# A change to a kernel

A Trainium2 kernel in raw Bass for eight cores. Each change is traced through the code before it is run; then its result is given, and at the end why.

## The inputs

From the reference program:

~~~python
D_MODEL = 1024
BATCH = 16
SEQ = 4096
DEPTH = 1
GRID_W = 64
CTX_LEN = 256
POOL_WIDTH = 512
POOL_WINDOWS = (2, 4, 8, 16)
POOL_GROUPS = len(POOL_WINDOWS)
POOL_GC = POOL_WIDTH // POOL_GROUPS
N_HEADS = 16
N_KV_HEADS = 4
GROUP = N_HEADS // N_KV_HEADS
HEAD_DIM = 64
ATTN_WIDTH = N_HEADS * HEAD_DIM
KV_WIDTH = N_KV_HEADS * HEAD_DIM
WINDOW = 128
Q_BLOCK = 128
ROPE_BASE = 10000.0
ROPE_AXIS_DIM = HEAD_DIM // 2
EPS = 1e-6
NEG_INF = -1e30
SPLITS = (POOL_WIDTH, POOL_WIDTH, ATTN_WIDTH, KV_WIDTH, KV_WIDTH, ATTN_WIDTH, 2 * D_MODEL)
IN_WIDTH = POOL_WIDTH * 2 + ATTN_WIDTH * 2 + KV_WIDTH * 2 + 2 * D_MODEL
K_OFF = 2 * POOL_WIDTH + ATTN_WIDTH
V_OFF = K_OFF + KV_WIDTH
kernel_name = "hybrid_pool_window_gqa_dit_block"
def setup_inputs(seed: int = 0) -> dict:
    key = jax.random.key(seed)
    ks = jax.random.split(key, 16)
    f32 = jnp.float32
    nrm = lambda k, shp, s: jax.random.normal(k, shp, f32) * s
    return {
        "x": nrm(ks[0], (BATCH, SEQ, D_MODEL), 1.0),
        "c": nrm(ks[1], (BATCH, D_MODEL), 1.0),
        "ctx": nrm(ks[2], (BATCH, CTX_LEN, D_MODEL), 1.0),
        "c_ctx": nrm(ks[3], (D_MODEL,), 1.0),
        "w_mod": nrm(ks[4], (DEPTH, D_MODEL, 3 * D_MODEL), 0.5 * D_MODEL ** -0.5),
        "b_mod": nrm(ks[5], (DEPTH, 3 * D_MODEL), 0.02),
        "norm_pre_g": 1.0 + nrm(ks[6], (DEPTH, D_MODEL), 0.05),
        "norm_post_g": 1.0 + nrm(ks[7], (DEPTH, D_MODEL), 0.05),
        "w_in": nrm(ks[8], (DEPTH, D_MODEL, IN_WIDTH), D_MODEL ** -0.5),
        "pool_w": nrm(ks[9], (DEPTH, POOL_GROUPS, POOL_GC, POOL_GC), POOL_GC ** -0.5),
        "pool_scale": 0.5 + nrm(ks[10], (DEPTH, POOL_WIDTH), 0.1),
        "sink": nrm(ks[11], (DEPTH, N_HEADS), 0.5),
        "w_branch_a": nrm(ks[12], (DEPTH, POOL_WIDTH, D_MODEL), POOL_WIDTH ** -0.5),
        "w_branch_b": nrm(ks[13], (DEPTH, ATTN_WIDTH, D_MODEL), ATTN_WIDTH ** -0.5),
        "w_out": nrm(ks[14], (DEPTH, D_MODEL, D_MODEL), D_MODEL ** -0.5),
    }
~~~

## The kernel

This version passes the check below. Parts that the changes do not touch are left out, as marked.

~~~python
import numpy as np
from contextlib import ExitStack
import concourse.bass as bass
import concourse.mybir as mybir
from concourse.ap import AP
from concourse.bass_utils import run_bass_kernel_spmd
F32 = mybir.dt.float32
BF16 = mybir.dt.bfloat16
AF = mybir.ActivationFunctionType
ALU = mybir.AluOpType
D = 1024
NCORES = 8
BPC = 2
CTX = 256
EPS = 1e-6
BIG = 3.0e38
NWB = 11
POOL_WINDOWS = (2, 4, 8, 16)
ENGINES = ("pe", "act", "dve", "pool", "sp")
class Buf:
    __slots__ = ("name", "last_w", "readers", "excl", "touch")
    def __init__(self, name, excl=False):
        self.name = name
        self.last_w = None
        self.readers = []
        self.touch = 0
        self.excl = excl
class Tracker:
    def __init__(self):
        self.ops = {e: [] for e in ENGINES}
        self.count = {}
        self.known = {e: {} for e in ENGINES}
        self.snap = {}
        self.opn = 0
    def _need(self, eng, ev, waits):
        if ev is None:
            return
        key, val = ev
        if eng == "pe" and key == "pe":
            return
        if self.known[eng].get(key, 0) >= val:
            return
        if val > self.count.get(key, 0):
            raise RuntimeError(f"pending event {ev} needed by {eng}")
        waits[key] = max(waits.get(key, 0), val)
    def _apply_waits(self, eng, waits):
        kn = self.known[eng]
        for key, val in waits.items():
            if kn.get(key, 0) < val:
                kn[key] = val
            sn = self.snap.get((key, val))
            if sn:
                for k2, v2 in sn.items():
                    if kn.get(k2, 0) < v2:
                        kn[k2] = v2
    def emit(self, eng, fn, reads=(), writes=(), inc=True, dma_sem=None):
# ... lines 57 to 92 left out
    def barrier(self):
        allv = dict(self.count)
        for eng in ENGINES:
            waits = {}
            for key, val in allv.items():
                if val > 0 and self.known[eng].get(key, 0) < val:
                    if eng == "pe" and key == "pe":
                        continue
                    waits[key] = val
            self._apply_waits(eng, waits)
            if waits:
                self.ops[eng].append((sorted(waits.items()), None, None))
    def final_wait(self, eng, keys):
        waits = {k: self.count[k] for k in keys if self.count.get(k, 0) > 0}
        self._apply_waits(eng, waits)
        self.ops[eng].append((sorted(waits.items()), None, None))
    def replay_engine(self, eng, eobj, sems):
        for waits, fn, incspec in self.ops[eng]:
            for key, val in waits:
                eobj.wait_ge(sems[key], val)
            if fn is None:
                continue
            ins = fn(eobj)
            if incspec is not None:
                ins.then_inc(sems[incspec[0]], incspec[1])
def rope_tables(L):
    nt = L // 128
    t = np.arange(L)
    freqs = (10000.0 ** (-np.arange(16, dtype=np.float64) / 16.0)).astype(np.float32)
    out = np.zeros((128, 2, L), np.float64)
    for a, pos in enumerate((t // 64, t % 64)):
        ang = (freqs[:, None] * pos.astype(np.float32)[None, :]).astype(np.float32).astype(np.float64)
        for g in range(4):
            out[32 * g + 16 * a:32 * g + 16 * a + 16, 0] = np.cos(ang)
            out[32 * g + 16 * a:32 * g + 16 * a + 16, 1] = np.sin(ang)
    return np.ascontiguousarray(out.reshape(128, 2, nt, 128).transpose(2, 0, 1, 3).reshape(nt, 128, 256).astype(np.float32))
def edge_tables():
    out = np.ones((2, 4, 8), np.float64)
    for g, w in enumerate(POOL_WINDOWS):
        h = w // 2
        for c in range(8):
            if c < h:
                out[0, g, c] = w / (c + h)
            back = 8 - c
            if back < h:
                out[1, g, c] = w / (back + h)
    return np.ascontiguousarray(np.broadcast_to(out.reshape(1, 64), (128, 64)).astype(np.float32))
def mask_tables():
    kk = np.arange(128)[:, None]
    qq = np.arange(128)[None, :]
    m = np.zeros((128, 2, 128), np.float32)
    m[:, 0, :] = np.where(qq <= kk, BIG, 0.0)
    m[:, 1, :] = np.where(kk <= qq, BIG, 0.0)
    return m.reshape(128, 256)
def build_program(L, STOP=0):
    NT = L // 128
    nc = bass.Bass("TRN2", target_bir_lowering=False, dynamic_dma_scratch_size=2048)
    def din(name, shape):
        return nc.dram_tensor(name, list(shape), F32, kind="ExternalInput").ap()
    x_d = din("x", [BPC, L, D])
    ctx_d = din("ctx", [BPC, CTX, D])
# ... lines 154 to 170 left out
    y_d = nc.dram_tensor("y", [BPC, L, D], F32, kind="ExternalOutput").ap()
    ggs_d = nc.dram_tensor("gg_scr", [BPC, D], F32, kind="ExternalOutput").ap()
    tr = Tracker()
    E = tr.emit
    es = ExitStack()
    semkeys = list(ENGINES)
    def pstep(t):
        return t[:].ap[0][0]
    def view(t, off, dims):
        a = t[:]
        return AP(a.tensor, a.offset + off, [[a.ap[0][0], 128]] + [list(d) for d in dims])
    def pview(t, p0, pn, off, dims):
        a = t[p0:p0 + pn]
        return AP(a.tensor, a.offset + off, [[a.ap[0][0], pn]] + [list(d) for d in dims])
    with es:
        def view2(t):
            a = t[:].bitcast(BF16)
            return AP(a.tensor, a.offset, [list(a.ap[0]), [1024, 8], [1, 1024]])
        def sb(name, shape, dt, stack=es):
            return stack.enter_context(nc.sbuf_tensor("s_" + name, list(shape), dt))
        W = sb("W", [128, NWB, 8, 512], BF16)
# ... lines 192 to 199 left out
        gs = sb("gs", [128, 32], F32)
        sh = sb("sh", [128, 32], F32)
        gg = sb("gg", [128, D], F32)
        esink = sb("esink", [128, 16], F32)
        NR = 4
        NH = 4
        NS = 4
# ... lines 207 to 212 left out
        hT = [sb(f"hT{i}", [128, 8, 128], BF16) for i in range(NH)]
# ... lines 214 to 218 left out
        XW = NR * 128 + 16
# ... lines 220 to 226 left out
        PT = sb("PT", [128, 5, 4, 512], BF16)
# ... lines 228 to 234 left out
        NPB = 8
        pbank = [es.enter_context(nc.psum_tensor(f"pb{i}", [128, 512], F32)) for i in range(NPB)]
        pbuf = [Buf(f"pb{i}", excl=True) for i in range(NPB)]
        def _lru(bufs):
            i = min(range(len(bufs)), key=lambda j: bufs[j].touch)
            tr.opn += 1
            bufs[i].touch = tr.opn
            return i
        def next_bank():
            i = _lru(pbuf)
            return pbank[i], pbuf[i]
        B = {}
        def bf(name):
            if name not in B:
                B[name] = Buf(name)
            return B[name]
        dma_sems = []
        def dsem(name):
            if name not in dma_sems:
                dma_sems.append(name)
            return name
        E("pool", lambda e: e.memset(mh[:], -0.5), writes=[bf("mh")])
        def ld(dst_ap, src_ap, bname):
            s_ = dsem("d_" + bname)
            E("sp", lambda e: e.dma_start(out=dst_ap, in_=src_ap), writes=[bf(bname)], dma_sem=s_)
        tmp_off = [0]
        def early(n):
            a = tmp_off[0]
            tmp_off[0] += n
            return xr[:, a:a + n]
        sinkb, cT, sc, mT, bmodT, gpreT = [early(n) for n in (16, 32, 32, 64, 24, 8)]
        brow = [ub[0:4, :], pview(sA, 0, 4, 0, [[1, 512]])]
        q1f = qT[1][0:4].bitcast(F32)
# ... lines 268 to 270 left out
        EARLY = [bf(n) for n in ("sinkb", "cT", "sc", "mT", "bmodT", "gpreT", "grow0")]
        def make_ident(t, n, nm):
            E("pool", lambda e: e.memset(t[:], 0.0), writes=[bf(nm)])
            E("pool", lambda e: e.affine_select(out=t[:], in_=t[:], pattern=[[-1, n]], compare_op=ALU.not_equal,
                                                fill=1.0, base=0, channel_multiplier=1),
              reads=[bf(nm)], writes=[bf(nm)])
        make_ident(ident4, 4, "ident4")
        make_ident(ident, 128, "ident")
        def f32_blocks(t, off):
            a = t[:].bitcast(F32)
            return AP(a.tensor, a.offset + off, [list(a.ap[0]), [1, 4096]])
        def f32_at(t, off, k, n):
            a = t[:].bitcast(F32)
            return AP(a.tensor, a.offset + off + k * 512, [list(a.ap[0]), [1, n]])
        wm_home = {0: (wmf[0], None), 1: (wmf[1], None), 2: (W, 7), 3: (W, 9), 4: (wmf[0], None), 5: (wmf[1], None)}
        def wm_bufs(blk):
            return [bf(f"wmf{blk % 2}")] if wm_home[blk][1] is None else [bf(f"W{wm_home[blk][1] + i}") for i in range(2)]
        def wm_rhs(blk, k):
            t, b0 = wm_home[blk]
            return t[:, k, :] if b0 is None else f32_at(t, b0 * 2048, k, 512)
        def load_wmod(blk, q):
            t, b0 = wm_home[blk]
            dst = view(t, 0, [[1, 4096]]) if b0 is None else f32_blocks(t, b0 * 2048)
            E(q, lambda e: e.dma_start(out=dst, in_=wmod_d[blk]), writes=wm_bufs(blk), dma_sem=dsem(f"d_wm{blk}"))
        def load_cast(dst, src, bname, reads=(), also=()):
            E("pool", lambda e: e.dma_start(out=dst, in_=src), reads=reads, writes=[bf(bname)] + list(also), dma_sem=dsem("d_c" + bname))
        def load_w(blk, reads=()):
            load_cast(view(W, blk * 4096, [[1, 4096]]), win_d[blk], f"W{blk}", reads=reads)
        def flat2(t):
            a = t[:].bitcast(BF16)
            return AP(a.tensor, a.offset, [list(a.ap[0]), [1, 8192]])
        def mod_mm(blk):
            pg, pgb = next_bank()
            for k in range(8):
                E("pe", lambda e, k=k: e.matmul(out=pg[0:4, :], lhsT=sc[:, k * 4:(k + 1) * 4], rhs=wm_rhs(blk, k),
                                                start=(k == 0), stop=(k == 7)),
                  reads=wm_bufs(blk) + [bf("sc")], writes=[pgb], inc=(k == 7))
            return pg, pgb
        def mod_row(blk, pg, pgb):
            mr, mrb = scr[blk % 2][0:4, :], bf(f"scr{blk % 2}")
            E("dve", lambda e: e.tensor_copy(out=mr, in_=pg[0:4, :]), reads=[pgb], writes=[mrb])
        def mod_fin(blk):
            mr, mrb = scr[blk % 2][0:4, :], bf(f"scr{blk % 2}")
            psA, psAb = next_bank()
            for cc in range(4):
                ch = blk * 4 + cc
                E("pe", lambda e, cc=cc, ch=ch: e.matmul(out=psA[:, ch * 4:(ch + 1) * 4], lhsT=mr[:, cc * 128:(cc + 1) * 128],
                                                         rhs=ident4[:], start=True, stop=True),
                  reads=[mrb, bf("ident4")], writes=[psAb], inc=(cc == 3))
            E("dve", lambda e: e.tensor_tensor(out=view(mT, blk * 16, [[4, 4], [1, 4]]), in0=view(psA, blk * 16, [[4, 4], [1, 4]]),
                                               in1=view(bmodT, blk * 4, [[1, 4], [0, 4]]), op=ALU.add),
              reads=[psAb, bf("bmodT")], writes=[bf("mT")])
        def gate_block(h):
            pg, pgb = mod_mm(4 + h)
            s, sb_ = next_scr()
            E("dve", lambda e: e.tensor_tensor(out=s[0:4, :], in0=pg[0:4, :], in1=brow[h], op=ALU.add), reads=[pgb, browb[h]], writes=[sb_])
            E("dve", lambda e: e.scalar_tensor_tensor(out=s[0:4, :], in0=s[0:4, :], scalar=32.0, in1=grow[h], op0=ALU.mult, op1=ALU.mult),
              reads=[sb_] + growb[h], writes=[sb_])
            E("sp", lambda e: e.dma_start(out=ggs_d[:, h * 512:(h + 1) * 512], in_=s[0:BPC, :]), reads=[sb_], writes=[bf(f"ggs{h}")],
              dma_sem=dsem(f"d_ggs{h}"))
        ld(cT, cT_d, "cT")
        load_wmod(0, "sp")
        load_wmod(1, "sp")
        ld(bmodT, bmodT_d, "bmodT")
        load_wmod(2, "sp")
        E("act", lambda e: e.activation(out=sc, in_=cT, func=AF.Tanh, scale=0.5), reads=[bf("cT")], writes=[bf("sc")])
        E("dve", lambda e: e.scalar_tensor_tensor(out=sc, in0=sc, scalar=1.0, in1=cT, op0=ALU.add, op1=ALU.mult),
          reads=[bf("sc"), bf("cT")], writes=[bf("sc")])
        E("dve", lambda e: e.tensor_scalar_mul(out=sc, in0=sc, scalar1=0.5), reads=[bf("sc")], writes=[bf("sc")])
        def mod_end():
            E("dve", lambda e: e.tensor_copy(out=sh[:], in_=mT[:, 0:32]), reads=[bf("mT")], writes=[bf("sh")])
            E("dve", lambda e: e.scalar_tensor_tensor(out=view(gs, 0, [[4, 8], [1, 4]]), in0=view(mT, 32, [[4, 8], [1, 4]]), scalar=1.0,
                                                      in1=view(gpreT, 0, [[1, 8], [0, 4]]), op0=ALU.add, op1=ALU.mult),
              reads=[bf("mT"), bf("gpreT")], writes=[bf("gs")])
            E("dve", lambda e: e.tensor_scalar_mul(out=gs[:], in0=gs[:], scalar1=32.0), reads=[bf("gs")], writes=[bf("gs")])
        def weights_a():
            load_w(0, reads=[bf("W7")])
            load_cast(view(PT, 0, [[1, 4096]]), wxa_d, "wxaT")
            load_w(2)
            load_w(3)
        def weights_b():
            load_wmod(4, "pool")
            load_wmod(5, "pool")
            load_w(4)
            load_w(5)
            load_w(6)
            load_cast(view(maskb, 0, [[1, 256]]), mask_d, "maskb")
        def weights_c():
            load_w(7)
            load_cast(view(Wa, 0, [[1, 4096]]), wa_d, "Wa", also=[bf("st2"), bf("st3")])
            load_w(8)
        def weights_d():
            load_cast(flat2(wmf[0]), wb_d, "wmf0")
            load_w(9)
            load_w(10)
            load_cast(flat2(wmf[1]), wout_d, "wmf1")
        def load_gg(b):
            E("sp", lambda e: e.dma_start(out=gg[:], in_=ggs_d[b:b + 1, :].partition_broadcast(128)),
              reads=[bf("ggs0"), bf("ggs1")], writes=[bf("gg")], dma_sem=dsem("d_gg"))
        TT = BPC * NT
        c_eps1 = float(D * EPS)
        c_eps2 = float(D * 16.0 * EPS)
        scr_n = [0]
        def next_scr():
            j = scr_n[0] % NS
            scr_n[0] += 1
            return scr[j], bf(f"scr{j}")
        def make_wp():
            for g in range(4):
                E("dve", lambda e, g=g: e.scalar_tensor_tensor(out=mg[:, g * 128:(g + 1) * 128], in0=scr[3][:, g * 128:(g + 1) * 128],
                                                               scalar=-1.0 / POOL_WINDOWS[g], in1=scr[2][:, g * 128:(g + 1) * 128],
                                                               op0=ALU.mult, op1=ALU.mult),
                  reads=[bf("scr2"), bf("scr3")], writes=[bf("Wp")])
        def fold_pool():
            for k in range(8):
                pb, pbb = next_bank()
                for g in range(4):
                    E("pe", lambda e, k=k, g=g, pb=pb: e.matmul(out=pb[:, g * 128:(g + 1) * 128], lhsT=view(PT, g * 1024 + k * 128, [[1, 128]]),
                                                                rhs=mg[:, g * 128:(g + 1) * 128], start=True, stop=True),
                      reads=[bf("wxaT"), bf("Wp")], writes=[pbb], inc=(g == 3))
                if k % 2 == 0:
                    E("act", lambda e, k=k, pb=pb: e.activation(out=W[:, 1, k, :], in_=pb[:, :], func=AF.Copy), reads=[pbb], writes=[bf("W1")])
                else:
                    E("dve", lambda e, k=k, pb=pb: e.tensor_copy(out=W[:, 1, k, :], in_=pb[:, :]), reads=[pbb], writes=[bf("W1b")])
        for j in range(NR):
# ... lines 396 to 400 left out
        def load_item(kind, j):
            slot = loads_n[0] % 2
            loads_n[0] += 1
            src = ctx_d[j // 2, (j % 2) * 128:(j % 2 + 1) * 128, :] if kind == "ctx" else x_d[j // NT, (j % NT) * 128:(j % NT + 1) * 128, :]
            E("sp", lambda e: e.dma_start(out=xs_[slot][:], in_=src), writes=[bf(f"xt{slot}")], dma_sem=dsem(f"d_x{slot}"))
        def load_rope(t):
            E("sp", lambda e: e.dma_start(out=view(ropet, 0, [[1, 256]]), in_=rope_d[t % NT]), writes=[bf("ropet")], dma_sem=dsem("d_rope"))
        def norm_src():
            slot = norms_n[0] % 2
            return xs_[slot][:], bf(f"xt{slot}")
        def norm_sq(src=None):
            xt, xb = src or norm_src()
            E("act", lambda e: e.activation(out=xsb[:], in_=xt, func=AF.Square, accum_out=small[:, 0:1]),
              reads=[xb], writes=[bf("xsb"), bf("ss")])
        def norm_rs():
            E("dve", lambda e: e.tensor_scalar_add(out=small[:, 1:2], in0=small[:, 0:1], scalar1=c_eps1), reads=[bf("ss")], writes=[bf("ssb")])
            E("pool", lambda e: e.tensor_tensor(out=small[:, 2:3], in0=small[:, 1:2], in1=mh[:], op=ALU.pow),
              reads=[bf("ssb"), bf("mh")], writes=[bf("rstd")])
        def norm_sc(src=None):
            xt, xb = src or norm_src()
            if src is None:
                norms_n[0] += 1
            E("act", lambda e: e.activation(out=xsb[:], in_=xt, func=AF.Copy, scale=small[:, 2:3]),
              reads=[xb, bf("rstd")], writes=[bf("xsb")])
        def norm_front(src=None):
            norm_sq(src)
            norm_rs()
            norm_sc(src)
        STAGE = [(PT, 2048, "st0"), (PT, 3072, "st1"), (Wa, 0, "st2"), (Wa, 1024, "st3")]
        def staged(i):
            t, off, nm = STAGE[i]
            a = t[:].bitcast(F32)
            return AP(a.tensor, a.offset + off, [list(a.ap[0]), [1, D]]), bf(nm)
        def load_staged(i, src, reads=()):
            dst, b_ = staged(i)
            E("sp", lambda e: e.dma_start(out=dst, in_=src), reads=reads, writes=[b_], dma_sem=dsem(f"d_st{i}"))
        def yb_bufs(k):
            return [bf(f"yb{k // 2}_{2 * (k % 2) + r}") for r in range(2)]
        FRONT = 3
        ALL_YB = [b for k in range(8) for b in yb_bufs(k)]
        def turn(dst, src, rd, wr, sem):
            E("sp", lambda e: e.dma_start(out=dst, in_=src, transpose=True), reads=rd, writes=wr, dma_sem=dsem(sem))
        def turn_pe(src, rds, ks=range(8)):
            pb, pbb = next_bank()
            tp = pb[:].bitcast(BF16)
            for k in ks:
                E("pe", lambda e, k=k: e.transpose(out=tp[:, k * 128:(k + 1) * 128], in_=src[:, k * 128:(k + 1) * 128], identity=ident[:]),
                  reads=rds[k] + [bf("ident")], writes=[pbb], inc=(k == ks[-1]))
            return tp, pbb
        def norm_mod(dst, nm, j, src=None, srcb=None, also=False, ks=range(8)):
            for k in ks:
                E("dve", lambda e, k=k: e.tensor_scalar(out=dst[:, k, :], in0=(dst[:, k, :] if src is None else src[:, k * 128:(k + 1) * 128]),
                                                        scalar1=gs[:, k * 4 + j:k * 4 + j + 1], scalar2=sh[:, k * 4 + j:k * 4 + j + 1],
                                                        op0=ALU.mult, op1=ALU.add),
                  reads=[bf(f"{nm}_{k}") if src is None else srcb, bf("gs"), bf("sh")], writes=[bf(f"{nm}_{k}")] + (also(k) if also else []))
        def turn_lat(t):
            if t > FRONT:
                turn(hT[t % NH][:], xsb[:], [bf("xsb")], [bf(f"hT{t % NH}_{k}") for k in range(8)], f"d_thT{t % NH}")
        turned = {}
        def mod_lat(t, ks=range(8)):
            if t > FRONT:
                norm_mod(hT[t % NH], f"hT{t % NH}", t // NT, ks=ks)
            else:
                if t not in turned:
                    turned[t] = turn_pe(xsb, [[bf("xsb")]] * 8)
                norm_mod(hT[t % NH], f"hT{t % NH}", t // NT, *turned[t], ks=ks)
        CT = [(hTc, "hTc"), (ybT[:], "ybTc")]
        def ct_also(j, k=None):
            if j:
                return [bf("ybT")]
            return ALL_YB if k is None else yb_bufs(k)
        def turn_front(dst, names, also=()):
            tp, tpb = turn_pe(xsb, [[bf("xsb")]] * 8)
            flat = AP(dst.tensor, dst.offset, [list(dst.ap[0]), [1, D]])
            E("act", lambda e: e.activation(out=flat, in_=tp, func=AF.Copy), reads=[tpb], writes=[bf(n) for n in names] + list(also))
        def turn_ctx(j):
            h, hn = CT[j]
            turn_front(h, [f"{hn}_{k}" for k in range(8)], ct_also(j))
        def mod_ctx(j):
            h, hn = CT[j]
            norm_mod(h, hn, 2, also=lambda k: ct_also(j, k))
        def tok_cols(pb, pbb, h, hn, wblk, c0, n, last=True, also=()):
            for k in range(8):
                E("pe", lambda e, k=k: e.matmul(out=pb[:, c0:c0 + n], lhsT=h[:, k, :], rhs=W[:, wblk, k, c0:c0 + n],
                                                start=(k == 0), stop=(k == 7)),
                  reads=[bf(f"{hn}_{k}"), bf(f"W{wblk}")] + list(also), writes=[pbb], inc=(k == 7 and last))
        def feat_cols(pb, pbb, h, hn, wblk, nch=4, last=True, also=()):
            for c in range(nch):
                for k in range(8):
                    E("pe", lambda e, c=c, k=k: e.matmul(out=pb[:, c * 128:(c + 1) * 128], lhsT=W[:, wblk, k, c * 128:(c + 1) * 128], rhs=h[:, k, :],
                                                         start=(k == 0), stop=(k == 7)),
                      reads=[bf(f"{hn}_{k}"), bf(f"W{wblk}")] + list(also), writes=[pbb], inc=(k == 7 and c == nch - 1 and last))
        def tok_block(t, wblk):
            pb, pbb = next_bank()
            tok_cols(pb, pbb, hT[t % NH], f"hT{t % NH}", wblk, 0, 512)
            return pb, pbb
        def feat_block(t, wblk, also=()):
            pb, pbb = next_bank()
            feat_cols(pb, pbb, hT[t % NH], f"hT{t % NH}", wblk, also=also)
            return pb, pbb
        def kv_mm(h, hn, also=()):
            pb, pbb = next_bank()
            feat_cols(pb, pbb, h, hn, 0, nch=2, last=False)
            tok_cols(pb, pbb, h, hn, 0, 256, 256, also=also)
            return pb, pbb
        def P_kv(t):
            pb, pbb = kv_mm(hT[t % NH], f"hT{t % NH}")
            r = t % NR
            rp, rpb = ropet, bf("ropet")
            E("act", lambda e: e.activation(out=Vr[r][:, :, 0:64], in_=view(pb, 256, [[64, 4], [1, 64]]), func=AF.Copy),
              reads=[pbb], writes=[bf(f"Vr{r}")])
            s, sb_ = next_scr()
            E("dve", lambda e: e.tensor_tensor(out=view(s, 0, [[128, 2], [1, 128]]), in0=view(pb, 0, [[128, 2], [1, 128]]),
                                               in1=view(rp, 0, [[0, 2], [1, 128]]), op=ALU.mult), reads=[pbb, rpb], writes=[sb_])
            E("dve", lambda e: e.tensor_tensor(out=view(s, 256, [[128, 2], [1, 128]]), in0=view(pb, 128, [[-128, 2], [1, 128]]),
                                               in1=view(rp, 128, [[0, 2], [1, 128]]), op=ALU.mult), reads=[pbb, rpb], writes=[sb_])
            for x in range(2):
                E("pool", lambda e, x=x: e.tensor_tensor(out=kT[r][:, x, :], in0=s[:, x * 128:(x + 1) * 128], in1=s[:, 256 + x * 128:384 + x * 128],
                                                         op=(ALU.subtract if x == 0 else ALU.add)), reads=[sb_], writes=[bf(f"kT{r}")])
        def ctx_kv(b, j):
            h, hn = CT[j]
            pb, pbb = kv_mm(h, hn, also=ct_also(j))
            E("act", lambda e: e.activation(out=vc[b % 2][:, j, :, 0:64], in_=view(pb, 256, [[64, 4], [1, 64]]), func=AF.Copy),
              reads=[pbb], writes=[bf(f"vc{b % 2}_{j}")])
            E("act", lambda e: e.activation(out=kTc[b % 2][:, :, j * 128:(j + 1) * 128], in_=view(pb, 0, [[128, 2], [1, 128]]), func=AF.Copy),
              reads=[pbb], writes=[bf(f"kTc{b % 2}_{j}")])
        def xpv(off, g0, ng, n):
            return view(xp, g0 * XW + off, [[XW, ng], [1, n]])
        def P_xa(t):
            pb, pbb = feat_block(t, 1, also=[bf("W1b")])
            r = t % NR
            E("act", lambda e: e.activation(out=xpv(8 + r * 128, 0, 4, 128), in_=view(pb, 0, [[128, 4], [1, 128]]), func=AF.Copy),
              reads=[pbb], writes=[bf(f"xp{r}")])
            if r == NR - 1 and (t + 1) % NT:
                E("pool", lambda e: e.tensor_copy(out=xpv(0, 0, 4, 8), in_=xpv(NR * 128, 0, 4, 8)), reads=[bf(f"xp{r}")], writes=[bf("xpl")])
            if r == 0:
                if t % NT:
                    E("pool", lambda e: e.tensor_copy(out=xpv(8 + NR * 128, 0, 4, 8), in_=xpv(8, 0, 4, 8)), reads=[bf("xp0")], writes=[bf("xpr")])
                else:
                    E("pool", lambda e: e.memset(xpv(0, 0, 4, 8), 0.0), writes=[bf("xpl")])
        def P_q(t):
            q = qT[t % 2]
            rp, rpb = ropet, bf("ropet")
            def mul(pbx, pbxb, cs):
                s, sb_ = next_scr()
                E("dve", lambda e: e.tensor_tensor(out=view(s, 0, [[128, 4], [1, 128]]), in0=view(pbx, 0, [[128, 4], [1, 128]]),
                                                   in1=view(rp, cs * 128, [[0, 4], [1, 128]]), op=ALU.mult), reads=[pbxb, rpb], writes=[sb_])
                return s, sb_
            def comb(x, a, b_, op):
                E("pool", lambda e: e.tensor_tensor(out=view(q, x * 512, [[1, 512]]), in0=a[0][:], in1=b_[0][:], op=op),
                  reads=[a[1], b_[1]], writes=[bf(f"qT{t % 2}_{x}")])
            p1, p1b = feat_block(t, 2)
            a = mul(p1, p1b, 0)
            d = mul(p1, p1b, 1)
            yield
            p2, p2b = feat_block(t, 3)
            c = mul(p2, p2b, 1)
            comb(0, a, c, ALU.subtract)
            e_ = mul(p2, p2b, 0)
            comb(1, d, e_, ALU.add)
            yield
        def gb(t, nb):
            pb, pbb = tok_block(t, 4 + nb)
            E("act", lambda e: e.activation(out=ttmp[:], in_=pb[:, :], func=AF.Tanh, scale=0.5), reads=[pbb], writes=[bf("ttmp")])
            E("dve", lambda e: e.scalar_tensor_tensor(out=Gb[:, nb * 512:(nb + 1) * 512], in0=ttmp[:], scalar=1.0, in1=pb[:, :],
                                                      op0=ALU.add, op1=ALU.mult),
              reads=[bf("ttmp"), pbb], writes=[bf(f"Gb{nb}")])
        def ga(t):
            pb, pbb = feat_block(t, 6)
            E("act", lambda e: e.activation(out=ttmp[:], in_=pb[:, :], func=AF.Tanh, scale=0.5), reads=[pbb], writes=[bf("ttmp")])
            E("dve", lambda e: e.scalar_tensor_tensor(out=Ga[:], in0=ttmp[:], scalar=1.0, in1=pb[:, :], op0=ALU.add, op1=ALU.mult),
              reads=[bf("ttmp"), pbb], writes=[bf("Ga")])
        def pool1(t):
            i, r = t % NT, t % NR
            o = 8 + r * 128
            if i == NT - 1:
                E("pool", lambda e: e.memset(xpv(8 + NR * 128, 0, 4, 8), 0.0), writes=[bf("xpr")])
            rd = [bf("xpl") if r == 0 else bf(f"xp{r - 1}"), bf(f"xp{r}"), bf("xpr") if r == NR - 1 else bf(f"xp{r + 1}")]
            a, b_ = bf("sA"), bf("sB")
            def av(g0, ng, off, n):
                return view(sA, g0 * 142 + off, [[142, ng], [1, n]])
            def bv(g0, ng, off, n):
                return view(sB, (g0 - 1) * 140 + off, [[140, ng], [1, n]])
            def add(out, x, y, reads, writes):
                E("pool", lambda e: e.tensor_tensor(out=out, in0=x, in1=y, op=ALU.add), reads=reads, writes=writes)
            add(av(0, 4, 0, 142), xpv(o - 8, 0, 4, 142), xpv(o - 7, 0, 4, 142), rd, [a])
            add(bv(1, 3, 0, 140), av(1, 3, 0, 140), av(1, 3, 2, 140), [a], [b_])
            add(av(2, 2, 0, 136), bv(2, 2, 0, 136), bv(2, 2, 4, 136), [b_], [a])
            add(bv(3, 1, 0, 128), av(3, 1, 0, 128), av(3, 1, 8, 128), [a], [b_])
            res = [(av(0, 1, 7, 128), a), (bv(1, 1, 6, 128), b_), (av(2, 1, 4, 128), a), (bv(3, 1, 0, 128), b_)]
            if i == 0 or i == NT - 1:
                sd = 0 if i == 0 else 1
                c0 = 0 if i == 0 else 120
                offs = [av(0, 1, 7 + c0, 8), bv(1, 1, 6 + c0, 8), av(2, 1, 4 + c0, 8), bv(3, 1, c0, 8)]
# ... lines 595 to 598 left out
        def pool2(t, res):
            r = t % NR
            for g in range(4):
                E("dve", lambda e, g=g: e.scalar_tensor_tensor(out=view(ya, g * 128, [[128, 1], [1, 128]]), in0=xpv(8 + r * 128, g, 1, 128),
                                                               scalar=float(POOL_WINDOWS[g]), in1=res[g][0], op0=ALU.mult, op1=ALU.subtract),
                  reads=[bf(f"xp{r}"), res[g][1]], writes=[bf(f"ya{g}")] + ([bf("ya")] if g == 0 else []))
            E("dve", lambda e: e.tensor_tensor(out=ya[:], in0=ya[:], in1=Ga[:], op=ALU.mult),
              reads=[bf(f"ya{g}") for g in range(4)] + [bf("Ga")], writes=[bf("ya")] + [bf(f"ya{g}") for g in range(4)])
        def blocks_of(t):
            i = t % NT
            out = []
            if i > 0:
                out.append(("lat", (t - 1) % NR, 0))
            out.append(("lat", t % NR, None))
            if i < NT - 1:
                out.append(("lat", (t + 1) % NR, 1))
            out += [("ctx", 0, None), ("ctx", 1, None)]
            return out
# ... lines 617 to 633 left out
        def mask(t, jb):
            mk = blocks_of(t)[jb][2]
            if mk is None:
                return
            for hh in range(2):
                v = view(PT, (jb * 4 + 2 * hh) * 512, [[128, 8], [1, 128]])
                bs = [bf(f"PT{jb}_{2 * hh}"), bf(f"PT{jb}_{2 * hh + 1}")]
                E("dve", lambda e, v=v: e.tensor_tensor(out=v, in0=v, in1=view(maskb, mk * 128, [[0, 8], [1, 128]]), op=ALU.min),
                  reads=bs + [bf("maskb")], writes=bs)
        def pv(t, g):
# ... lines 644 to 659 left out
            for r in range(4):
                co = (4 * g + r) * 64
                E("dve", lambda e, r=r, co=co: e.scalar_tensor_tensor(out=yb[:, co:co + 64], in0=ob[:, r * 128:r * 128 + 64],
                                                                     scalar=small[:, rc + r:rc + r + 1], in1=Gb[:, co:co + 64],
                                                                     op0=ALU.mult, op1=ALU.mult),
                  reads=[obb, bf(f"rec{g}"), bf(f"Gb{g // 2}")], writes=[bf(f"yb{g}_{r}")])
        def do_ybT(t):
            if t >= FRONT:
                turn(ybT[:], yb[:], ALL_YB, [bf("ybT")], "d_tyb")
            else:
                tp, tpb = turn_pe(yb, [yb_bufs(c) for c in range(8)])
                E("dve", lambda e: e.tensor_copy(out=view(ybT, 0, [[1, 1024]]), in_=tp), reads=[tpb], writes=[bf("ybT")])
        tm_n = [0]
        def gm(t, wblk):
            j = tm_n[0] % 2
            tm_n[0] += 1
            pb, pbb = tok_block(t, wblk)
            E("act", lambda e: e.activation(out=Tm[j][:], in_=pb[:, :], func=AF.Tanh, scale=0.5), reads=[pbb], writes=[bf(f"Tm{j}")])
            return Tm[j], bf(f"Tm{j}")
        def gate_mul(tm, pb, pbb, s, sb_):
            E("dve", lambda e: e.scalar_tensor_tensor(out=s[:], in0=tm[0][:], scalar=1.0, in1=pb[:, :], op0=ALU.add, op1=ALU.mult),
              reads=[tm[1], pbb], writes=[sb_])
            return s, sb_
        def A_mm(tm, rd):
            pa, pab = next_bank()
            for k in range(4):
                E("pe", lambda e, k=k: e.matmul(out=pa[:, :], lhsT=ya[:, k * 128:(k + 1) * 128], rhs=Wa[:, k, rd * 512:(rd + 1) * 512],
                                                start=(k == 0), stop=(k == 3)),
                  reads=[bf("ya"), bf("Wa")], writes=[pab], inc=(k == 3))
            return gate_mul(tm, pa, pab, ub, bf("ub"))
        def B_mm(tm, rd, u):
            pbk, pbkb = next_bank()
            for k in range(8):
                E("pe", lambda e, k=k: e.matmul(out=pbk[:, :], lhsT=ybT[:, k, :], rhs=Wb[:, k, rd * 512:(rd + 1) * 512],
                                                start=(k == 0), stop=(k == 7)),
                  reads=[bf("ybT"), bf("wmf0")], writes=[pbkb], inc=(k == 7))
            v = gate_mul(tm, pbk, pbkb, *next_scr())
            E("pool", lambda e: e.tensor_tensor(out=mg[:, rd * 512:(rd + 1) * 512], in0=u[0][:], in1=v[0][:], op=ALU.add),
              reads=[u[1], v[1]], writes=[bf(f"mg{rd}")] + ([bf("Wp")] if rd == 0 else []))
        def do_mgT(t):
            if t >= FRONT - 1:
                turn(mgT[:], mg[:], [bf("mg0"), bf("mg1")], [bf("mgT")], "d_tmg")
            else:
                tp, tpb = turn_pe(mg, [[bf(f"mg{c // 4}")] for c in range(8)])
                E("act", lambda e: e.activation(out=view(mgT, 0, [[1, 1024]]), in_=tp, func=AF.Copy), reads=[tpb], writes=[bf("mgT")])
        def turn_mg_half(h):
            tp, tpb = turn_pe(mg, [[bf(f"mg{c // 4}")] for c in range(8)], ks=range(4 * h, 4 * h + 4))
            E("act", lambda e: e.activation(out=view(hT[TT % NH], h * 512, [[1, 512]]), in_=tp[:, h * 512:(h + 1) * 512], func=AF.Copy),
              reads=[tpb], writes=[bf(f"hT{TT % NH}_{k}") for k in range(4 * h, 4 * h + 4)])
        def last_evac(t, so):
            slot = (norms_n[0] - 1) % 2
            xt, xb = xs_[slot], bf(f"xt{slot}")
            for nb in range(2):
                s, sb_ = so[nb]
                E("dve", lambda e, nb=nb, s=s: e.scalar_tensor_tensor(out=xt[:, nb * 512:(nb + 1) * 512], in0=s[:], scalar=small[:, 6:7],
                                                                    in1=xt[:, nb * 512:(nb + 1) * 512], op0=ALU.mult, op1=ALU.add),
                  reads=[sb_, bf("r2"), xb], writes=[bf(f"xl{nb}")])
                E("sp", lambda e, nb=nb: e.dma_start(out=y_d[t // NT, (t % NT) * 128:(t % NT + 1) * 128, nb * 512:(nb + 1) * 512],
                                                     in_=xt[:, nb * 512:(nb + 1) * 512]),
                  reads=[bf(f"xl{nb}")], writes=[bf(f"xl{nb}")], dma_sem=dsem(f"d_yl{nb}"))
        def finish():
            t = TT - 1
# ... lines 722 to 734 left out
            turn_mg_half(1)
            so = [out_mm(t, nb, hT[TT % NH], f"hT{TT % NH}") for nb in range(2)]
            out_stat(t)
            last_evac(t, so)
        def load_res(t):
            E("sp", lambda e: e.dma_start(out=xr[:], in_=x_d[t // NT, (t % NT) * 128:(t % NT + 1) * 128, :]), writes=[bf("xr0"), bf("xr1")] + (EARLY if t == 0 else []),
              dma_sem=dsem("d_xr"))
        def out_mm(t, nb, src=mgT, nm=None):
            pb, pbb = next_bank()
            for k in range(8):
                E("pe", lambda e, k=k: e.matmul(out=pb[:, :], lhsT=src[:, k, :], rhs=Wo[:, k, nb * 512:(nb + 1) * 512],
                                                start=(k == 0), stop=(k == 7)),
                  reads=[bf(f"{nm}_{k}") if nm else bf("mgT"), bf("wmf1")], writes=[pbb], inc=(k == 7))
            E("act", lambda e: e.activation(out=ttmp[:], in_=pb[:, :], func=AF.Square, accum_out=small[:, 3 + nb:4 + nb]),
              reads=[pbb], writes=[bf("ttmp"), bf(f"ss2_{nb}")])
            s, sb_ = next_scr()
            E("dve", lambda e: e.tensor_tensor(out=s[:], in0=pb[:, :], in1=gg[:, nb * 512:(nb + 1) * 512], op=ALU.mult),
              reads=[pbb, bf("gg")], writes=[sb_])
            return s, sb_
        def out_stat(t):
            E("dve", lambda e: e.scalar_tensor_tensor(out=small[:, 5:6], in0=small[:, 3:4], scalar=c_eps2, in1=small[:, 4:5], op0=ALU.add, op1=ALU.add),
              reads=[bf("ss2_0"), bf("ss2_1")], writes=[bf("ss2s")])
            E("pool", lambda e: e.tensor_tensor(out=small[:, 6:7], in0=small[:, 5:6], in1=mh[:], op=ALU.pow),
              reads=[bf("ss2s"), bf("mh")], writes=[bf("r2")])
        def out_evac(t, so):
            for nb in range(2):
                s, sb_ = so[nb]
                E("dve", lambda e, nb=nb, s=s: e.scalar_tensor_tensor(out=xr[:, nb * 512:(nb + 1) * 512], in0=s[:], scalar=small[:, 6:7],
                                                                    in1=xr[:, nb * 512:(nb + 1) * 512], op0=ALU.mult, op1=ALU.add),
                  reads=[sb_, bf("r2"), bf(f"xr{nb}")], writes=[bf(f"xr{nb}")])
            E("sp", lambda e: e.dma_start(out=y_d[t // NT, (t % NT) * 128:(t % NT + 1) * 128, :], in_=xr[:]), reads=[bf("xr0"), bf("xr1")], writes=[bf("xr0"), bf("xr1")],
              dma_sem=dsem("d_y"))
        seq = [("ctx", 0), ("ctx", 1)] + [("lat", t) for t in range(2, TT)]
        seq_n = [0]
        def next_load():
            if seq_n[0] < len(seq):
                load_item(*seq[seq_n[0]])
                seq_n[0] += 1
        def start_loads():
            next_load()
            next_load()
        def period(p):
            hasA, hasG, hasP, hasO = 0 <= p < TT, 0 <= p - 1 < TT, 0 <= p + 1 < TT, 0 <= p - 2 < TT
            nxt = p >= 0 and p + 2 < TT
            nb = len(blocks_of(p)) if hasA else 0
            visits = iter(range(nb))
            pend = []
            def vis():
                for m in pend:
                    mask(p, m)
                pend.clear()
                jb = next(visits, None)
                if jb is not None:
                    visit(p, jb)
                    pend.append(jb)
            if p == 1:
                load_gg(0)
            if hasO:
                load_res(p - 2)
            vis()
            if hasP:
                P_kv(p + 1)
            if hasG:
                tm = gm(p - 1, 7)
            vis()
            if hasG:
                u = A_mm(tm, 0)
            if hasO:
                so = [out_mm(p - 2, nb_) for nb_ in range(2)]
                out_stat(p - 2)
                if (p - 1) % NT == 0 and p - 1 < TT:
                    load_gg((p - 1) // NT)
            vis()
            if hasP:
                P_xa(p + 1)
            if hasG:
# ... lines 811 to 814 left out
            if nxt:
                norm_sq()
            q = P_q(p + 1) if hasP else iter(())
            next(q, None)
            if nxt:
                norm_rs()
            next(q, None)
            if p + 2 < TT:
                load_rope(p + 2)
            vis()
            if nxt:
                norm_sc()
                next_load()
                turn_lat(p + 2)
            if hasG:
                B_mm(tm, 0, u)
            if hasG:
                tm = gm(p - 1, 9)
            vis()
            if hasG:
                u = A_mm(tm, 1)
            if hasA:
                res = pool1(p)
                pv(p, 0)
                pv(p, 1)
            if hasG:
                tm = gm(p - 1, 10)
            if hasA:
                pv(p, 2)
                pv(p, 3)
            if hasG:
                B_mm(tm, 1, u)
            if nxt:
                mod_lat(p + 2, range(4))
            if hasA:
                ga(p)
                do_ybT(p)
            if hasP:
                gb(p + 1, 0)
            if nxt:
                mod_lat(p + 2, range(4, 8))
            if hasG:
                do_mgT(p - 1)
            if hasP:
                gb(p + 1, 1)
            if hasA:
                pool2(p, res)
        start_loads()
        load_wmod(3, "sp")
        ld(gpreT, gpreT_d, "gpreT")
        for i in range(2):
            load_staged(i, x_d[0, i * 128:(i + 1) * 128, :])
        ld(scr[2][:], pscale_d.partition_broadcast(128), "scr2")
        ld(scr[3][:], poolw_d, "scr3")
        load_rope(0)
        ld(sinkb, sink_d.partition_broadcast(128), "sinkb")
        ld(view(edge, 0, [[1, 64]]), edge_d, "edge")
        for h in range(2):
            for dst, b_, src, nm in ((brow[h], [browb[h]], bgate_d, "br"), (grow[h], growb[h], gpost_d, "gr")):
                E("sp", lambda e, dst=dst, src=src, h=h: e.dma_start(out=dst, in_=src[:, h * 512:(h + 1) * 512].partition_broadcast(4)),
                  writes=b_, dma_sem=dsem(f"d_{nm}{h}"))
        g0 = mod_mm(0)
        mod_row(0, *g0)
        weights_a()
        for j in range(2):
            load_staged(2 + j, ctx_d[1, j * 128:(j + 1) * 128, :], reads=[bf("W0")] if j == 0 else [])
        norm_front()
        g1 = mod_mm(1)
        mod_fin(0)
        turn_ctx(0)
        mod_row(1, *g1)
        norm_front()
        g2 = mod_mm(2)
        mod_fin(1)
        turn_ctx(1)
        mod_row(2, *g2)
        norm_front(staged(0))
        g3 = mod_mm(3)
        mod_fin(2)
        turn_front(hT[0][:], [f"hT0_{k}" for k in range(8)])
        mod_row(3, *g3)
        norm_front(staged(1))
        weights_b()
        mod_fin(3)
        mod_end()
        E("act", lambda e: e.activation(out=esink[:], in_=sinkb, func=AF.Exp), reads=[bf("sinkb")], writes=[bf("esink")])
        make_wp()
        mod_ctx(0)
        ctx_kv(0, 0)
        mod_ctx(1)
        ctx_kv(0, 1)
        turn_front(hT[1][:], [f"hT1_{k}" for k in range(8)])
        norm_mod(hT[0], "hT0", 0)
        fold_pool()
        P_kv(0)
        norm_front(staged(2))
        P_xa(0)
        turn_ctx(0)
        mod_ctx(0)
        norm_front(staged(3))
        q = P_q(0)
        next(q)
        ctx_kv(1, 0)
        turn_ctx(1)
        mod_ctx(1)
        next(q)
        ctx_kv(1, 1)
        norm_mod(hT[1], "hT1", 0)
        next_load()
        next_load()
        load_rope(1)
        weights_c()
        gate_block(0)
        gate_block(1)
        weights_d()
        gb(0, 0)
        gb(0, 1)
        for p in range(0, TT):
            period(p)
        finish()
        tr.final_wait("sp", [k for k in dma_sems if k.startswith("d_y")])
        print("sbuf remaining", nc.sbuf_bytes_remaining, {e: len(tr.ops[e]) for e in ENGINES})
        sems = {}
        for k in list(ENGINES) + dma_sems:
            sems[k] = es.enter_context(nc.semaphore(k))
        with nc.Block() as block:
            @block.sync
            def _(e):
                tr.replay_engine("sp", e, sems)
            @block.scalar
            def _(e):
                tr.replay_engine("act", e, sems)
            @block.vector
            def _(e):
                tr.replay_engine("dve", e, sems)
            @block.gpsimd
            def _(e):
                tr.replay_engine("pool", e, sems)
            @block.tensor
            def _(e):
                tr.replay_engine("pe", e, sems)
    return nc
# ... lines 957 to 959 left out
    def split_halves(a, nr):
        a = a.reshape(D, 4, nr, 2, 2, 16)
        return a.transpose(0, 4, 2, 1, 3, 5).reshape(D, -1)
# ... lines 963 to 972 left out
    def blocks(a):
        n = a.shape[1] // 512
        return f(a.reshape(8, 128, n, 512).transpose(2, 1, 0, 3).reshape(n, 128, 4096))
    def rows(a):
        return f(a.reshape(-1, 128, a.shape[1]).transpose(1, 0, 2).reshape(128, -1))
# ... lines 978 to 997 left out
_PROGRAMS = {}
# ... lines 999 to 1004 left out
    Bn, L, _ = x.shape
# ... lines 1006 to 1026 left out
def kernel(**inputs):
    return kernel_impl(**inputs)
~~~

## The check

Each version is built for the chip and then run in the instruction-level simulator with its race detector on. The run must end, and the outputs must be finite and agree with the reference within bounds. A version can fail by a data race, a semaphore race, a deadlock, NaN or inf, wrong values, a read of memory that it has not written, or a refusal by the build. The simulator fills memory that was never written with NaN and refuses most reads of bytes that still belong to an earlier tile. The race detector takes semaphore waits and drains, with what follows from them, as order. Queue order serves between TensorE's matmuls and transposes, except in the row-tile case below; on another engine it does not order a compute instruction's write after an earlier compute instruction's read, whatever the distance. It also counts as data races, when nothing orders them, two engines on one PSUM bank and 32-partition quadrant, reads included; two matmuls from different row tiles of one tiling mode into one bank and quadrant; and two Pool instructions in which different Q7 cores both read or both write the same 16 partitions, the cores being counted from each operand's start partition. A wait on an engine's compute instruction covers its earlier compute instructions. Most reads of SBUF or PSUM bytes last written under another tensor's name are refused, padding included.

## Change 1, to the kernel above

~~~diff
--- before.py
+++ after.py
@@ -337,14 +337,16 @@
         E("dve", lambda e: e.scalar_tensor_tensor(out=sc, in0=sc, scalar=1.0, in1=cT, op0=ALU.add, op1=ALU.mult),
           reads=[bf("sc"), bf("cT")], writes=[bf("sc")])
         E("dve", lambda e: e.tensor_scalar_mul(out=sc, in0=sc, scalar1=0.5), reads=[bf("sc")], writes=[bf("sc")])
-        def mod_end():
-            E("dve", lambda e: e.tensor_copy(out=sh[:], in_=mT[:, 0:32]), reads=[bf("mT")], writes=[bf("sh")])
-            E("dve", lambda e: e.scalar_tensor_tensor(out=view(gs, 0, [[4, 8], [1, 4]]), in0=view(mT, 32, [[4, 8], [1, 4]]), scalar=1.0,
-                                                      in1=view(gpreT, 0, [[1, 8], [0, 4]]), op0=ALU.add, op1=ALU.mult),
-              reads=[bf("mT"), bf("gpreT")], writes=[bf("gs")])
-            E("dve", lambda e: e.tensor_scalar_mul(out=gs[:], in0=gs[:], scalar1=32.0), reads=[bf("gs")], writes=[bf("gs")])
+        def mod_end(h):
+            if h == 0:
+                E("dve", lambda e: e.tensor_copy(out=sh[:], in_=mT[:, 0:32]), reads=[bf("mT")], writes=[bf("sh")])
+            E("dve", lambda e: e.scalar_tensor_tensor(out=view(gs, h * 16, [[4, 4], [1, 4]]), in0=view(mT, 32 + h * 16, [[4, 4], [1, 4]]), scalar=1.0,
+                                                      in1=view(gpreT, h * 4, [[1, 4], [0, 4]]), op0=ALU.add, op1=ALU.mult),
+              reads=[bf("mT"), bf("gpreT")], writes=[bf(f"gs{h}")])
+            E("dve", lambda e: e.tensor_scalar_mul(out=gs[:, h * 16:h * 16 + 16], in0=gs[:, h * 16:h * 16 + 16], scalar1=32.0),
+              reads=[bf(f"gs{h}")], writes=[bf(f"gs{h}")])
         def weights_a():
-            load_w(0, reads=[bf("W7")])
+            load_w(0, reads=[bf("W9")])
             load_cast(view(PT, 0, [[1, 4096]]), wxa_d, "wxaT")
             load_w(2)
             load_w(3)
@@ -452,7 +454,7 @@
                 E("dve", lambda e, k=k: e.tensor_scalar(out=dst[:, k, :], in0=(dst[:, k, :] if src is None else src[:, k * 128:(k + 1) * 128]),
                                                         scalar1=gs[:, k * 4 + j:k * 4 + j + 1], scalar2=sh[:, k * 4 + j:k * 4 + j + 1],
                                                         op0=ALU.mult, op1=ALU.add),
-                  reads=[bf(f"{nm}_{k}") if src is None else srcb, bf("gs"), bf("sh")], writes=[bf(f"{nm}_{k}")] + (also(k) if also else []))
+                  reads=[bf(f"{nm}_{k}") if src is None else srcb, bf(f"gs{k // 4}"), bf("sh")], writes=[bf(f"{nm}_{k}")] + (also(k) if also else []))
         def turn_lat(t):
             if t > FRONT:
                 turn(hT[t % NH][:], xsb[:], [bf("xsb")], [bf(f"hT{t % NH}_{k}") for k in range(8)], f"d_thT{t % NH}")
@@ -476,9 +478,9 @@
         def turn_ctx(j):
             h, hn = CT[j]
             turn_front(h, [f"{hn}_{k}" for k in range(8)], ct_also(j))
-        def mod_ctx(j):
+        def mod_ctx(j, ks=range(8)):
             h, hn = CT[j]
-            norm_mod(h, hn, 2, also=lambda k: ct_also(j, k))
+            norm_mod(h, hn, 2, also=(lambda k: []) if j else (lambda k: ct_also(j, k)), ks=ks)
         def tok_cols(pb, pbb, h, hn, wblk, c0, n, last=True, also=()):
             for k in range(8):
                 E("pe", lambda e, k=k: e.matmul(out=pb[:, c0:c0 + n], lhsT=h[:, k, :], rhs=W[:, wblk, k, c0:c0 + n],
@@ -777,7 +779,7 @@
             hasA, hasG, hasP, hasO = 0 <= p < TT, 0 <= p - 1 < TT, 0 <= p + 1 < TT, 0 <= p - 2 < TT
             nxt = p >= 0 and p + 2 < TT
             nb = len(blocks_of(p)) if hasA else 0
-            visits = iter(range(nb))
+            visits = iter([0, 2, 1, 3] if p == 0 and nb == 4 else range(nb))
             pend = []
             def vis():
                 for m in pend:
@@ -848,9 +850,12 @@
                 mod_lat(p + 2, range(4))
             if hasA:
                 ga(p)
+            if hasA and p:
                 do_ybT(p)
             if hasP:
                 gb(p + 1, 0)
+            if p == 0:
+                do_ybT(p)
             if nxt:
                 mod_lat(p + 2, range(4, 8))
             if hasG:
@@ -859,71 +864,85 @@
                 gb(p + 1, 1)
             if hasA:
                 pool2(p, res)
+        LO, HI = range(4), range(4, 8)
+        H0 = [f"hT0_{k}" for k in range(8)]
+        H1 = [f"hT1_{k}" for k in range(8)]
         start_loads()
+        load_staged(0, x_d[0, 0:128, :])
         load_wmod(3, "sp")
         ld(gpreT, gpreT_d, "gpreT")
-        for i in range(2):
-            load_staged(i, x_d[0, i * 128:(i + 1) * 128, :])
         ld(scr[2][:], pscale_d.partition_broadcast(128), "scr2")
         ld(scr[3][:], poolw_d, "scr3")
         load_rope(0)
+        load_staged(1, x_d[0, 128:256, :])
         ld(sinkb, sink_d.partition_broadcast(128), "sinkb")
         ld(view(edge, 0, [[1, 64]]), edge_d, "edge")
+        g0 = mod_mm(0)
+        mod_row(0, *g0)
+        norm_front()
+        weights_a()
+        for j in range(2):
+            load_staged(2 + j, ctx_d[1, j * 128:(j + 1) * 128, :], reads=[bf("W0")] if j == 0 else [])
         for h in range(2):
             for dst, b_, src, nm in ((brow[h], [browb[h]], bgate_d, "br"), (grow[h], growb[h], gpost_d, "gr")):
                 E("sp", lambda e, dst=dst, src=src, h=h: e.dma_start(out=dst, in_=src[:, h * 512:(h + 1) * 512].partition_broadcast(4)),
                   writes=b_, dma_sem=dsem(f"d_{nm}{h}"))
-        g0 = mod_mm(0)
-        mod_row(0, *g0)
-        weights_a()
-        for j in range(2):
-            load_staged(2 + j, ctx_d[1, j * 128:(j + 1) * 128, :], reads=[bf("W0")] if j == 0 else [])
-        norm_front()
         g1 = mod_mm(1)
         mod_fin(0)
         turn_ctx(0)
         mod_row(1, *g1)
         norm_front()
+        next_load()
+        next_load()
         g2 = mod_mm(2)
         mod_fin(1)
         turn_ctx(1)
         mod_row(2, *g2)
-        norm_front(staged(0))
+        norm_sq(staged(0))
         g3 = mod_mm(3)
         mod_fin(2)
-        turn_front(hT[0][:], [f"hT0_{k}" for k in range(8)])
+        mod_end(0)
+        norm_rs()
+        norm_sc(staged(0))
+        mod_ctx(0, LO)
+        mod_ctx(1, LO)
+        make_wp()
+        turn_front(hT[0][:], H0)
         mod_row(3, *g3)
-        norm_front(staged(1))
+        mod_fin(3)
+        mod_end(1)
+        mod_ctx(0, HI)
+        mod_ctx(1, HI)
         weights_b()
-        mod_fin(3)
-        mod_end()
+        ctx_kv(0, 0)
+        ctx_kv(0, 1)
+        norm_sq(staged(1))
+        norm_mod(hT[0], "hT0", 0)
+        norm_rs()
+        norm_sc(staged(1))
+        P_kv(0)
+        fold_pool()
+        turn_front(hT[1][:], H1)
         E("act", lambda e: e.activation(out=esink[:], in_=sinkb, func=AF.Exp), reads=[bf("sinkb")], writes=[bf("esink")])
-        make_wp()
-        mod_ctx(0)
-        ctx_kv(0, 0)
-        mod_ctx(1)
-        ctx_kv(0, 1)
-        turn_front(hT[1][:], [f"hT1_{k}" for k in range(8)])
-        norm_mod(hT[0], "hT0", 0)
-        fold_pool()
-        P_kv(0)
-        norm_front(staged(2))
+        norm_sq(staged(2))
         P_xa(0)
+        norm_rs()
+        norm_sc(staged(2))
         turn_ctx(0)
-        mod_ctx(0)
-        norm_front(staged(3))
+        norm_sq(staged(3))
         q = P_q(0)
         next(q)
+        mod_ctx(0)
+        norm_rs()
+        norm_sc(staged(3))
+        turn_ctx(1)
         ctx_kv(1, 0)
-        turn_ctx(1)
         mod_ctx(1)
+        weights_c()
         next(q)
         ctx_kv(1, 1)
         norm_mod(hT[1], "hT1", 0)
-        next_load()
-        next_load()
         load_rope(1)
-        weights_c()
         gate_block(0)
         gate_block(1)
         weights_d()
~~~

### Trace

1. Hunks in order.
- `mod_end(h)` splits the `gs` write into columns 0-15 and 16-31, under the new names `gs0` and `gs1`. `sh` is written only for h=0.
- `weights_a` makes the W0 load wait on W9 instead of W7.
- `norm_mod` reads `gs{k // 4}`.
- `mod_ctx` takes `ks` and no longer lists `ybT` as written when j=1.
- Period 0 visits key blocks in the order 0, 2, 1, 3.
- In period 0 `do_ybT` moves behind `gb(1, 0)`.
- The prelude is reordered: loads, norms, turns, `make_wp`, `fold_pool`, `weights_b`, `weights_c`, `esink` and the two `next_load` calls.
The bodies of `emit`, `visit`, part of `pv`, the `hTc`/`xs_`/`growb` definitions and four lines of `period` are left out; no guess is made about them.

2. Indices in `mod_end`. `mod_fin(blk)` writes mT columns blk*16..blk*16+15. `sh` takes mT 0-31, blocks 0 and 1; both fins precede `mod_end(0)`. For h=0 the scale comes from mT 32-47, block 2, and `mod_fin(2)` stands directly above. For h=1 it is mT 48-63, block 3, behind `mod_fin(3)`. `gpreT` offset h*4 with `[1, 4]` covers 0-3 and 4-7. Together they write all 32 columns of `gs`, each multiplied by 32.0 once.

3. Does a reader use the wrong half? Column k*4+j with j≤2: k=3 gives at most 14, in gs0; k=4 gives at least 16, in gs1. `k // 4` agrees. LO calls need `gs0` and `sh` only. HI calls and `norm_mod(hT[0], ...)` follow `mod_end(1)`. No printed line still names `bf("gs")`.

4. Could `mod_fin(3)` disturb `mod_end(0)`? Both use `bf("mT")`, and the columns are disjoint as well. Closed.

5. `load_w(0, reads=[bf("W9")])`. `load_wmod(3, "sp")` writes W9 and W10 and is emitted before `weights_a`, so its event exists. W0 shares no bytes with blocks 7-10, so dropping the W7 wait exposes nothing. `load_w(7)` itself lists W7 as written, whose readers are the `mod_mm(2)` matmuls. The added reader of W9 only makes `load_w(9)` wait more.

6. The dropped `ybT` name for j=1. Question: can `do_ybT(0)`, which writes only `bf("ybT")`, race with `mod_ctx(1)` or with its readers? `turn_ctx(1)` still writes both `ybTc_k` and `ybT`. `kv_mm(..., also=ct_also(1))` has `tok_cols` read both `ybTc_k` and `ybT`, so those matmuls wait for the DVE writes, and `do_ybT` waits for those matmuls. The `feat_cols` matmuls come earlier on PE, and a wait on an instruction covers the earlier ones. So DVE mod, then PE, then the `do_ybT` copy is a chain. The second `turn_ctx(1)` lists `ybTc_k` too, whose writers are the mods and whose readers are ctx_kv(0,1). It closes. With j=0, `yb_bufs(k)` is still passed; `also` as a lambda is truthy and returns a list in both cases.

7. xsb lifetimes in the new order. ctx0: sc, `turn_ctx(0)`. ctx1: sc, `turn_ctx(1)`. `norm_sq(staged(0))` overwrites xsb after that turn; `norm_sc(staged(0))`, then `turn_front(hT[0])`. `norm_sq(staged(1))` comes after it, sc, then `turn_front(hT[1])`. `norm_sq(staged(2))` after that, sc, `turn_ctx(0)`; `norm_sq(staged(3))`, sc, `turn_ctx(1)`. Each turn reads its own tile. `ss` and `rstd` are never overwritten between a sq and its rs, or between an rs and its sc.

8. Held PSUM banks, eight with LRU choice. g1: one `mod_fin` and one turn before `mod_row(1)`. g2: the same. g3: `mod_fin(2)` and `turn_front(hT[0])` before `mod_row(3)`; the mods and `make_wp` take none. Two banks taken against eight. In period 0 the `turned[2]` bank is held over ga, gb(1,0) and ybT, three banks in either order.

9. hTc and ybT contents. The first ctx pair is turned, modded LO and HI, then used by ctx_kv(0,0) and ctx_kv(0,1). The second `turn_ctx(0)` follows ctx_kv(0,0), is modded by `mod_ctx(0)`, and then ctx_kv(1,0) reads it. The second `turn_ctx(1)` follows ctx_kv(0,1), then mod, then ctx_kv(1,1). Right batches: vc[0], vc[1].

10. Scratch. `mod_row` uses scr0, scr1, scr0, scr1. `mod_fin(2)` reads scr0 and `mod_fin(3)` reads scr1 before any `next_scr`. `make_wp` reads scr2 and scr3, loaded earlier, and writes mg as Wp. P_kv(0) takes scr0; P_q(0) takes 1, 2, 3, 0, all after `make_wp`. `fold_pool` precedes P_xa(0), which needs W1 and W1b. P_kv(0) uses block 0 only, so its place before the fold is harmless.

11. Aliased regions. Staged 0 and 1 occupy PT bf16 elements 4096-8191, wxaT 0-4095. Staged 2 and 3 lie in Wa; `weights_c` loads Wa with `also` st2 and st3, and is emitted after `norm_sc(staged(3))`, so it waits for both. `weights_b` writes wmf0 and wmf1, read last by mod_mm(0) and mod_mm(1). The brow and grow loads precede both gate blocks; no printed prelude line between the old and new places writes ub, sA or qT[1].

12. Early `next_load` pair. `loads_n` is 2, so slots 0 and 1 get lat 2 and lat 3. Their last readers, the ctx norms, are emitted before. Period 0 reads slot 0 with `norms_n` = 2, which is lat 2; its own `next_load` puts lat 4 into slot 0 after `norm_sc`. The parity used by `last_evac` is unchanged.

13. Could a queue lock? SP waits for W0 at staged 2, W0 (pool) waits for d_wm3, and that DMA is earlier on SP. The later `next_load` waits for ACT norms whose pool `pow` sits before or after `weights_a` without needing a later SP item. Every printed wait refers to an already emitted event, as `_need` requires, so emission order is a valid order.

14. Visit order. `blocks_of(0)` is lat 0, lat 1 (mask 1), ctx 0, ctx 1; nb is 4. Printed `vis()` calls before `pv` number five: jb 0, 2, 1, 3, then a last mask flush. jb 1 needs kT1 from P_kv(1), emitted before the second `vis`. Its mask runs at the next `vis`, before `pv`. How `visit` clears the old PT names (wxaT, st0, st1) is left out; jb 0 is still first, and if names go by jb each block keeps its own. The old readers for lat 1 are the `fold_pool` matmuls, earlier on PE than the visit's matmuls, and a wait on an instruction covers the earlier ones.

15. `do_ybT(0)` after `gb(1, 0)`: gb overwrites Gb half 0, whose readers are `pv(0, 0)` and `pv(0, 1)`, already emitted; yb is untouched by it. ybT is first used in period 1.

16. Weighing. No printed line gives a missing order, a stale bank or a wrong half. The riskiest new access is the untagged `mod_ctx(1)` write to ybT, closed by the `tok_cols` reads of `ybTc_k` and `ybT`. Second is the visit order over aliased PT, partly unseen. The forecast is that the version passes.

Verdict before the run: it passes the check (chance of passing: 87 in 100).

### Result

The version passed the check. It also gave the right result on a Trainium2 chip.

## Why change 1 passed

A near version read memory that it had not written, or went out of bounds:

~~~text
RuntimeError: Attempt to read data for sbuf tensor s_esink (id: 18) accessed memory that's uninitialized
~~~

From that version to this one:

~~~diff
--- before.py
+++ after.py
@@ -924,4 +924,5 @@
         fold_pool()
         turn_front(hT[1][:], H1)
+        E("act", lambda e: e.activation(out=esink[:], in_=sinkb, func=AF.Exp), reads=[bf("sinkb")], writes=[bf("esink")])
         norm_sq(staged(2))
         P_xa(0)
~~~

The prelude hunk keeps `E("act", lambda e: e.activation(out=esink[:], in_=sinkb, func=AF.Exp), ...)` as an unchanged context line while the lines around it are deleted and re-added, so that it now stands after `turn_front(hT[1][:], H1)` instead of just before `make_wp()`. It is the only printed writer of `esink`. The near version differs by that line alone, and the simulator stopped on uninitialized `s_esink`. The message names no reader; likely it is in the left-out lines of `pv`, first called in `period(0)`.

In this version the Exp is emitted before any `period(p)`. Its source `sinkb` is loaded earlier by `ld(sinkb, ...)` and named in `reads`. `sinkb` lies inside `xr`, but `load_res(0)` comes only in period 2 and writes `EARLY`, which includes `bf("sinkb")`.

The other risk is `mod_ctx(1)` no longer listing `ybT`. `turn_ctx(1)` still writes both names, and `tok_cols` reads `ybTc_k` with `ct_also(1)`. The later `do_ybT(0)` write of `ybT` therefore follows those matmuls, which follow the DVE writes. The halves of `gs` also fit: `mod_fin(2)` precedes `mod_end(0)`, `mod_fin(3)` precedes `mod_end(1)`, and readers use `gs{k // 4}`.

The rule that unwritten memory must as a rule not be read comes from the check and the message.

The trace in hindsight. The forecast was right. Steps 2, 3, 6, 7 and 12 carried it with printed lines: the `gs` halves, the `ybT` names, the `xsb` order and the slot parity. Step 1 lists `esink` among the moved items, but no later step asks who writes it before its first reader, which is the place the near version shows to be fragile. Step 14 rested on the left-out `visit` for the aliased `PT` names; the pass settles that doubt for the simulator, and the stated correct chip result supports the values there.

To carry over. When a long prelude is reordered by deleting and re-adding lines, match each deleted write with its new place, account for the unchanged lines between them, and check that a one-time table such as `esink` is still written before the first period and after its source load.
